# A change to a kernel

A Trainium2 kernel in raw Bass. Each change is traced through the code before it is run; then its result is given, and at the end why.

## The inputs

From the reference program:

~~~python
D_MODEL = 1024
BATCH = 1
SEQ = 256
DEPTH = 1
DEC_BATCH = 1
DEC_SEQ = 1024
PAST_LEN = 256
GRID_W = 64
HEAD_DIM = 64
D_A = 512
H_A = D_A // HEAD_DIM
D_B = 512
H_B = D_B // HEAD_DIM
R_DECAY = 64
R_ICLR = 64
R_GATE = 128
WIN_ROWS = 8
WIN_COLS = 16
D_FF = 2816
N_MOD = 6
D_IN = 3 * D_A + R_DECAY + R_ICLR + R_GATE + 3 * D_B + 2 * D_MODEL
EPS = 1e-6
GN_EPS = 64e-5
DECAY_SCALE = 0.606531
NEG_INF = -1e30
Q_BLOCK = 128
ATTN_SCALE = HEAD_DIM ** -0.5
kernel_name = "hybrid_rwkv7_natten_prefix_denoise_step"
_drawn_inputs = setup_inputs
def setup_inputs(seed: int = 0) -> dict:
    key = jax.random.key(seed)
    ks = jax.random.split(key, 31)
    nrm = lambda i, shape, scale=1.0: scale * jax.random.normal(ks[i], shape, jnp.float32)
    conv_center = jnp.array([0.0, 1.0, 0.0], jnp.float32)[None, :, None]
    return {
        'x_prompt': nrm(0, (BATCH, SEQ, D_MODEL)),
        'x_sample': nrm(1, (DEC_BATCH, DEC_SEQ, D_MODEL)),
        'c': nrm(2, (DEC_BATCH, D_MODEL)),
        'cache_k': nrm(3, (DEC_BATCH, DEPTH, H_B, PAST_LEN, HEAD_DIM)),
        'cache_v': nrm(4, (DEC_BATCH, DEPTH, H_B, PAST_LEN, HEAD_DIM)),
        'state_rwkv': nrm(5, (DEC_BATCH, DEPTH, 2, H_A, HEAD_DIM, HEAD_DIM), 0.5),
        'c_ctx': nrm(6, (D_MODEL,)),
        'norm1_g': 1.0 + nrm(7, (DEPTH, D_MODEL), 0.02),
        'norm2_g': 1.0 + nrm(8, (DEPTH, D_MODEL), 0.02),
        'w_ada': nrm(9, (DEPTH, D_MODEL, N_MOD * D_MODEL), 0.5 * D_MODEL ** -0.5),
        'b_ada': nrm(10, (DEPTH, N_MOD * D_MODEL), 0.01),
        'w_in': nrm(11, (DEPTH, D_MODEL, D_IN), D_MODEL ** -0.5),
        'conv_rkv': conv_center + nrm(12, (DEPTH, 3, 3 * D_A), 0.3),
        'decay_w0': nrm(13, (DEPTH, 2, D_A), 0.5),
        'decay_up': nrm(14, (DEPTH, 2, R_DECAY, D_A), 0.5 * R_DECAY ** -0.5),
        'iclr_a0': nrm(15, (DEPTH, 2, D_A), 0.5),
        'iclr_up': nrm(16, (DEPTH, 2, R_ICLR, D_A), 0.5 * R_ICLR ** -0.5),
        'gate_up': nrm(17, (DEPTH, R_GATE, D_A), R_GATE ** -0.5),
        'k_k': 0.85 + nrm(18, (DEPTH, D_A), 0.1),
        'k_a': 1.0 + nrm(19, (DEPTH, D_A), 0.1),
        'r_k': nrm(20, (DEPTH, H_A, HEAD_DIM), 0.5),
        'gn_w': 1.0 + nrm(21, (DEPTH, D_A), 0.02),
        'gn_b': nrm(22, (DEPTH, D_A), 0.01),
        'rel_bias': nrm(23, (DEPTH, H_B, 2 * WIN_ROWS - 1, 2 * WIN_COLS - 1), 0.5),
        'w_out_a': nrm(24, (DEPTH, D_A, D_MODEL), D_A ** -0.5),
        'w_out_b': nrm(25, (DEPTH, D_B, D_MODEL), D_B ** -0.5),
        'w_out': nrm(26, (DEPTH, D_MODEL, D_MODEL), D_MODEL ** -0.5),
        'w_ffn_up': nrm(27, (DEPTH, D_MODEL, 2 * D_FF), D_MODEL ** -0.5),
        'conv_ffn': conv_center + nrm(28, (DEPTH, 3, D_FF), 0.3),
        'w_ffn_down': nrm(29, (DEPTH, D_FF, D_MODEL), D_FF ** -0.5),
        'norm_f_g': 1.0 + nrm(30, (D_MODEL,), 0.02),
    }
def setup_inputs(seed=0):
    import zlib
    import numpy as np
    out = dict(_drawn_inputs(seed))
    spreads = {}
    factors = {'cache_k': 52.024,
     'cache_v': 43.92,
     'state_rwkv': 8.0,
     'norm2_g': 8.0,
     'k_k': 11.069,
     'gn_w': 33.308,
     'gn_b': 63.964,
     'rel_bias': 58.749,
     'norm_f_g': 2.749}
    for name, (base, spread) in spreads.items():
        noise = np.random.default_rng([zlib.crc32(name.encode()), seed]).standard_normal(out[name].shape)
        drawn = base * np.exp(spread * noise) if base else spread * noise
        out[name] = __import__('jax').numpy.asarray(drawn.astype(out[name].dtype))
    for name, factor in factors.items():
        out[name] = (out[name] * factor).astype(out[name].dtype)
    return out
~~~

## The kernel

This version passes the check below. Parts that the changes do not touch are left out, as marked.

~~~python
import concourse.bass as bass
from concourse import mybir
from concourse.alu_op_type import AluOpType as ALU
from contextlib import ExitStack, contextmanager
import numpy as np
F32 = mybir.dt.float32
F32R = mybir.dt.float32r
ACT = mybir.ActivationFunctionType
AX = mybir.AxisListType
P = 128
D = 1024
KB = D // P
CTX, LAT = 256, 1024
T = CTX + LAT
# ... lines 15 to 20 left out
ROWS = LAT // GRID
# ... lines 22 to 47 left out
        at, n = CONSTS[name]
# ... lines 49 to 60 left out
    before = [s < t, s > t]
# ... lines 62 to 76 left out
class Steps:
# ... lines 78 to 84 left out
    def link(self, ins):
        self.step(ins)
        self.settle()
    @contextmanager
    def loop(self, first, last, per):
        before = self.n
# ... lines 91 to 95 left out
def one_head(view, h):
    return view[64 * h:64 * h + 64]
def build(nc, dram):
    ctx = ExitStack()
    with ctx:
        def sem(name):
            return ctx.enter_context(nc.semaphore(name))
        WORDS = 53200
        MEMORY_AT = -(-nc.sbuf_base // 32) * 32
        placed = []
        PS = ctx.enter_context(nc.psum_tensor("PS", [P, 8, 512], F32))
        def view(at, *dims, dtype=F32):
            n = int(np.prod(dims))
            assert at + n <= WORDS, (at, dims)
            placed.append(nc.alloc_sbuf_tensor_at(f"buffer{len(placed)}", [P, n], dtype, offset=MEMORY_AT + 4 * at, align_bytes=4))
            v = placed[-1][:, :]
            if len(dims) == 2:
                v = v.rearrange("p (a b) -> p a b", b=dims[1])
            if len(dims) == 3:
                v = v.rearrange("p (a b c) -> p a b c", b=dims[1], c=dims[2])
            return v
        class Space:
            def __init__(self, at):
                self.at = at
            def __call__(self, *dims, dtype=F32):
                v = view(self.at, *dims, dtype=dtype)
# ... lines 122 to 126 left out
        mod = keep(48, 2)
# ... lines 128 to 151 left out
        RING = WORDS - 6 * KB * P
        ring = Space(RING)
        raw = [ring(KB, P) for _ in range(2)]
        hi, lo = [None, None], [None, None]
        for s in range(2):
            hi[s], lo[s] = ring(KB, P, dtype=F32R), ring(KB, P, dtype=F32R)
        s1 = Space(FREE)
        hH = s1(KB, T, dtype=F32R)
        ybT = s1(NP, T)
        AFTER_YB = s1.at
        LO_AT = AFTER_YB + 12 * T
        h_full = view(LO_AT, KB, T)
        hL = view(LO_AT, KB, T, dtype=F32R)
        UPPER = LO_AT + KB * T
        x10 = s1(TB, D)
        diag = s1(TB, P)
        sq = s1(2, D)
        assert s1.at <= LO_AT
        s2 = Space(AFTER_YB)
        qkv_lo = view(s2.at, 3, KB, P, dtype=F32R)
        qkv_ring = s2(3, KB, P)
        NU = 4 + ROWS
        qbd = s2(NU, P)
        kT = s2(T)
        vtok = s2(TB, P)
        vodd = s2(TB - 3, P)
        kctok = s2(2, P)
        kcT = s2(CTX)
# ... lines 180 to 185 stand in the diff
        rowstat = s2(3, 3)
        assert s2.at <= LO_AT
        s2 = Space(UPPER)
        pT = [pT, view(s2.at, 6, P)]
        val_T = s2(T)
        qkv_hi = s2(3, KB, P, dtype=F32R)
# ... lines 192 to 201 stand in the diff
        ada_in = [sem(f"ada_in{s}") for s in range(4)]
        ada_used = sem("ada_used")
        sumsq_done = sem("sumsq_done")
        diag_ready = sem("diag_ready")
        cond_ready = sem("cond_ready")
        mod_done = sem("mod_done")
        gsc_ready = sem("gsc_ready")
        h_done = sem("h_done")
        h_rounded, h_split = sem("h_rounded"), sem("h_split")
        qkv_split = sem("qkv_split")
        h_out_a, h_out_d = sem("h_out_a"), sem("h_out_d")
        act_steps, dve_steps, pool_steps = (sem(n) for n in ("act_steps", "dve_steps", "pool_steps"))
        qkv_in = [sem(f"qkv_in{s}") for s in range(3)]
        cache_in = [sem(f"cache_in{s}") for s in range(3)]
        proj_done = sem("proj_done")
        proj_out_a, proj_out_d = sem("proj_out_a"), sem("proj_out_d")
        vodd_in = sem("vodd_in")
        newkv_out = sem("newkv_out")
        scored = sem("scored")
        win_out, ctx_out = sem("win_out"), sem("ctx_out")
        max_ready, exp_done, recip_ready, p_ready = (sem(n) for n in ("max_ready", "exp_done", "recip_ready", "p_ready"))
        pt_done = sem("pt_done")
        pt_out_a, pt_out_d = sem("pt_out_a"), sem("pt_out_d")
        o_done, o_out = sem("o_done"), sem("o_out")
        zeroed = sem("zeroed")
        PROJ = 16
        PROJ_A, PROJ_D = 10, 6
        def unit_window(u):
            r = u - 4
            r0 = min(max(r - WIN_R // 2, 0), ROWS - WIN_R)
            return r0, (r0 - r + WIN_R - 1) * 64
        def unit_keys(u):
            if u < 4:
                return [(vtok, 0), (vtok, 1)]
            r0, _ = unit_window(u)
            src = [(vtok, 2 + r0 // 2 + b) for b in range(4)] if r0 % 2 == 0 else \
# ... lines 238 to 244 stand in the diff
        kk = s3(NP, T)
        KK_AT = LO_AT
        ya = s3(NP, T)
        assert s3.at == UPPER
        xwa = s3(T)
        SXG_AT = s3.at
        sxg = s3(T)
        assert s3.at <= RING
        codes = view(WORDS - 4 * NP * P, 2, 2, NP * P)
        w3 = Space(FREE + KB * T)
        ZP = T + 3
        zpad = w3(2, ZP)
        convt = w3(ZP - 2)
        w3 = Space(FREE + KB * T)
        kksq = w3(2, T)
        inv_tok = w3(TB, 8)
        norm8 = w3(T)
        sd_tok = view(WORDS - TB * 8, TB, 8)
        wk = Space(FREE)
        AR = wk(2, NP, 192)
        GB = wk(2, NP, 192)
        GK = wk(2, NP, 192)
        Bt = wk(2, NP, P)
        Kt = wk(2, NP, P)
        Vt = wk(2, NP, P)
        Q = wk(2, NP, P)
        S = wk(2, NP, P)
# ... lines 272 to 288 left out
        assert wk.at <= WORDS - 4 * NP * P, wk.at
# ... lines 290 to 322 left out
        hL4 = view(FREE + KB * T, KB, T, dtype=F32R)
        yb4 = view(KK_AT, NP, T)
        mix = view(FREE + 2 * KB * T, KB, T)
        mixL = view(FREE + 2 * KB * T, KB, T, dtype=F32R)
        assert FREE + 3 * KB * T == LO_AT
        gates = view(UPPER, 2, T)
        mixH = view(FREE, KB, T, dtype=F32R)
        x_again = view(FREE + KB * T, TB, D)
        X1_AT = KK_AT + 4
        x1 = view(X1_AT, KB, T)
        x1sq = view(UPPER + 4, T)
        x1sq_sum = view(UPPER + 4 + T, T)
        assert UPPER + 4 + 2 * T <= RING
        diag2 = view(FREE + 2 * KB * T, TB, P)
        h2H = view(FREE, KB, T, dtype=F32R)
        h2_scaled_x = view(FREE + KB * T, KB, T)
        h2L = view(FREE + KB * T, KB, T, dtype=F32R)
        s5 = Space(FREE + 2 * KB * T)
        factH = s5(3, T, dtype=F32R)
        factL = view(s5.at, 3, T, dtype=F32R)
# ... lines 343 to 348 left out
        y_tok = view(FREE, 4, D)
        y_sq = view(FREE + 4 * D, D)
        gain_f = view(FREE + 5 * D, D)
        tstat = view(FREE + 6 * D, 2, TB)
# ... lines 353 to 371 left out
        xt_done, xt_out, x1_out = (sem(n) for n in ("xt_done", "xt_out", "x1_out"))
        x1sq_ready, x1sq_added, ms_done, ms_ready, diag2_ready, rs_done, h2_scaled, h2_rounded, h2_ready = (
            sem(n) for n in ("x1sq_ready", "x1sq_added", "ms_done", "ms_ready", "diag2_ready", "rs_done", "h2_scaled",
                             "h2_rounded", "h2_ready"))
        u_copied, uconv_ready, gelu_ready, fact_ready, fact_rounded, fact_split, down_out = (
            sem(n) for n in ("u_copied", "uconv_ready", "gelu_ready", "fact_ready", "fact_rounded", "fact_split",
                             "down_out"))
        gain_in, yt_done, yss_ready, y_ready = (sem(n) for n in ("gain_in", "yt_done", "yss_ready", "y_ready"))
        y_stored = [sem(f"y_stored{s}") for s in range(4)]
        block = ctx.enter_context(nc.Block())
        @block.sync
        def _(sp):
            sp.dma_start(cst, dram["consts"]).then_inc(consts_in, 16)
            sp.dma_start(prm, dram["params"]).then_inc(consts_in, 16)
            sp.dma_start(cond_raw.rearrange("p c k -> p (c k)"), dram["cond"].to_broadcast([P, 2 * D])).then_inc(consts_in, 16)
            def load_first(q):
                if q >= 4:
                    sp.wait_ge(ada_used, 2 * q - 6)
                sp.dma_start(ada_first[:, q % 4, :].rearrange("p (a k) -> p a k", k=D),
                             dram["w_ada"][2 * q:2 * q + 2].rearrange("a p k -> p a k")).then_inc(ada_in[q % 4], 16)
            for q in range(2):
                load_first(q)
            for b in range(TB):
                sp.dma_start(x10[:, b, :], dram["x"][b]).then_inc(x_in[b], 16)
                if b in (3, 6):
# ... lines 397 to 405 stand in the diff
                for s, col in enumerate((B_Q, B_K, B_V)):
# ... lines 407 to 412 stand in the diff
                for hh in range(2):
                    rb = dram["rel"]
# ... lines 415 to 422 stand in the diff
                sp.dma_start(vodd[64:128, :, :], vtok[0:64, 3:3 + nodd, :]).then_inc(vodd_in, 16)
                sp.wait_ge(proj_out_d, i * PROJ_D + PROJ_D)
                sp.dma_start(dram["new_k"][bass.ds(i, 1)].rearrange("a b s c -> s (a b) c"), newk[:, :, :]).then_inc(newkv_out, 16)
                sp.dma_start(dram["new_v"][bass.ds(i, 1)].rearrange("a b s c -> s (a b) c"), vtok[:, 0:2, :]).then_inc(newkv_out, 16)
                if first:
                    sp.wait_ge(h_split, KB)
# ... lines 429 to 436 stand in the diff
            def load_tile(s, src, split=None):
                if split is not None:
                    sp.wait_ge(w_split, split)
                sp.dma_start(raw[s].rearrange("p k n -> p (k n)"), src).then_inc(w_in[s], 16)
            def w_in_block(idx):
                return dram["w_in"][bass.ds(idx, 1)].rearrange("a p n -> p (a n)")
            sp.wait_ge(proj_done, (NP - 1) * PROJ + 1 + 12)
            for s in range(2):
                load_tile(s, w_in_block(s))
            sp.wait_ge(o_out, NP * 2 * NU)
            sp.dma_start(dram["yb_kept"], ybT.rearrange("p j t -> p (j t)")).then_inc(yb_kept, 16)
            with sp.Fori(1, RKV_TILES // 2) as i:
                for s in range(2):
                    load_tile(s, w_in_block(i * 2 + s), i * 2 + (s - 1))
            sp.wait_ge(w_used, RKV_TILES)
            sp.dma_start(codes[:, :, :, :].rearrange("p q d n -> p (q d n)"), dram["codes"]).then_inc(state_in, 16)
            sp.wait_ge(z_out, 14)
            sp.dma_start(dram["sxg_kept"], sxg).then_inc(sxg_kept, 16)
            sp.wait_ge(si_zeroed, 1)
            for d in range(2):
                for h in range(2):
                    sp.dma_start(SI[64 * h:64 * h + 64, d, :, 64 * h:64 * h + 64],
                                 dram["state"][d, :, 64 * h:64 * h + 64, :].rearrange("j v k -> v j k")).then_inc(state_in, 16)
            for d in range(2):
                sp.wait_ge(fin_read, d + 1)
                for h in range(2):
                    sp.dma_start(dram["new_state"][d, :, 64 * h:64 * h + 64, :].rearrange("j v k -> v j k"),
# ... lines 464 to 467 left out
            sp.dma_start(gate_w, dram["gate_up"]).then_inc(gate_in, 16)
            sp.dma_start(sxg, dram["sxg_kept"]).then_inc(gate_in, 16)
            sp.dma_start(yb4.rearrange("p j t -> p (j t)"), dram["yb_kept"]).then_inc(yb_again, 16)
            def load_mix(n, first):
                for q, (gate, out) in enumerate(((B_GA, "w_oa"), (B_GB, "w_ob"))):
# ... lines 473 to 475 left out
                    sp.dma_start(raw[1][:, 0:NP, :].rearrange("p k n -> p (k n)"),
                                 dram[out][bass.ds(n, 1)].rearrange("a p n -> p (a n)")).then_inc(w_in[1], 16)
# ... lines 478 to 480 left out
            for n in range(KB):
                if n == 1:
                    sp.wait_ge(mix_mm, 2 * KB)
                load_tile(n % 2, dram["w_o"][n], WO_TILE + n - (0 if n < 2 else 1))
                if n == 1:
                    sp.wait_ge(w_used, WO_TILE)
                    for b in range(TB):
                        sp.dma_start(x_again[:, b, :], dram["x"][b]).then_inc(x_in[b], 16)
            def load_up(i, odd):
                tile, _ = up_at(i, odd)
                for s in range(2):
                    load_tile(s, dram["w_up"][bass.ds(i * 2 + (odd + s * FB), 1)].rearrange("a p n -> p (a n)"), tile + (s - 1))
            def load_down(i):
                tile, _ = down_at(i)
                for s in range(2):
                    load_tile(s, dram["w_down"][bass.ds(i * 2 + (s - 2), 1)].rearrange("a p n -> p (a n)"), tile + (s - 1))
# ... lines 497 to 504 left out
            sp.dma_start(gain_f, dram["norm_f"].to_broadcast([P, D])).then_inc(gain_in, 16)
            for b in range(TB):
                sp.wait_ge(y_ready, b + 1)
                sp.dma_start(dram["y"][b], y_tok[:, b % 4, :]).then_inc(y_stored[b % 4], 16)
# ... lines 509 to 513 left out
        def _(pe):
# ... lines 515 to 523 left out
                    if k >= 2:
                        pe.wait_ge(h_out_a if g == 1 else h_out_d, (k - 1) if g == 1 else 2 * (k - 2) + (1 if g == 0 else 2))
                    for b in range(t0 // P, (t0 + n) // P):
                        ins = mm(PS[:, bank, b * P - t0:b * P - t0 + P], x10[:, b, k * P:(k + 1) * P], diag[:, b, :],
                                 start=True, stop=True)
                    ins.then_inc(h_done, 1)
            pe.wait_ge(h_out_a, KB)
            pe.wait_ge(h_out_d, 2 * KB)
            pe.wait_ge(h_split, KB)
            pe.wait_ge(mod_done, 1)
            mm(PS[:, 0, 0:64], ident, ident[:, 0:64], start=True, stop=True).then_inc(proj_done, 1)
            mm(PS[:, 0, 0:64], ident, ident[:, 0:64], start=True, stop=True).then_inc(o_done, 1)
            def attention(i):
                def project(s, g):
                    t0, n = SEGS[g]
                    for k in range(KB):
                        ins = split_mm(PS[:, (0, 3, 2)[s] + g, 0:n], qkv_hi[:, s, k, :], qkv_lo[:, s, k, :],
                                       hH[:, k, t0:t0 + n], hL[:, k, t0:t0 + n], k == 0, k == KB - 1)
                    return ins
                pe.wait_ge(qkv_split, i * 3 + 1)
                for g in range(3):
                    ins = project(0, g)
                    ins.then_inc(proj_done, 1)
                pe.wait_ge(qkv_split, i * 3 + 2)
                for g in range(3):
# ... lines 549 to 554 stand in the diff
                pe.wait_ge(cache_in[0], i * 16 + 16)
                pe.wait_ge(proj_out_a, i * PROJ_A + 2)
                for b in range(2):
                    ins = pe.transpose(PS[:, 1, b * P:(b + 1) * P], kctok[:, b, :], ident)
                ins.then_inc(proj_done, 1)
                pe.wait_ge(qkv_split, i * 3 + 3)
                for n, (bank, ready, at) in enumerate([(2, proj_out_a, i * PROJ_A + 3), (3, proj_out_d, i * PROJ_D + 1),
                                                       (4, proj_out_d, i * PROJ_D + 2)]):
                    pe.wait_ge(ready, at)
                    project(2, n).then_inc(proj_done, 1)
                pe.wait_ge(proj_out_d, i * PROJ_D + 3)
                for b in range(2):
                    ins = pe.transpose(PS[:, 5, b * P:(b + 1) * P], kT[:, b * P:(b + 1) * P], ident)
                ins.then_inc(proj_done, 1)
                pe.wait_ge(proj_out_a, i * PROJ_A + 7)
                for n in range(3):
                    for b in range(4 * n, min(4 * n + 4, TB)):
                        ins = pe.transpose(PS[:, 2 + n, (b % 4) * P:(b % 4 + 1) * P], val_T[:, b * P:(b + 1) * P], ident)
                    ins.then_inc(proj_done, 1)
                pe.wait_ge(proj_out_a, i * PROJ_A + PROJ_A)
                pe.wait_ge(proj_out_d, i * PROJ_D + PROJ_D)
                pe.wait_ge(cache_in[1], i * 16 + 16)
                for t in range(NU + 3):
                    if t < NU:
                        u, bank = t, 2 * (t % 2)
                        if u >= 2:
                            pe.wait_ge(ctx_out, i * NU + (u - 1))
# ... lines 582 to 589 left out
                    if 2 <= t < NU + 2:
                        u = t - 2
                        nb = 2 if u < 4 else 6
                        pe.wait_ge(p_ready, i * NU + u + 1)
                        if u >= 1:
                            pe.wait_ge(pt_out_a, i * NU + u)
# ... lines 596 to 602 left out
                    if t >= 3:
                        u = t - 3
                        nb = 2 if u < 4 else 6
                        pe.wait_ge(pt_out_a, i * NU + u + 1)
                        if u >= 4:
                            pe.wait_ge(pt_out_d, i * ROWS + (u - 3))
                        if u >= 1:
                            pe.wait_ge(o_out, i * 2 * NU + 2 * u)
# ... lines 611 to 614 left out
                        ins.then_inc(o_done, 1)
                pe.wait_ge(o_out, i * 2 * NU + 2 * NU)
            with pe.Fori(0, NP) as i:
                attention(i)
            pe.wait_ge(o_out, NP * 2 * NU)
# ... lines 620 to 669 left out
            def code_products(e, at):
                for q in range(2):
                    for j in range(NP):
                        ins = mm(PS[:, 0, (q * NP + j) * C:(q * NP + j + 1) * C], codes[:, q, e, j * P:(j + 1) * P],
                                 xwa[:, bass.ds(at, C)], start=True, stop=True)
# ... lines 675 to 738 left out
            def seq_y(n, d, half):
# ... lines 740 to 742 left out
                for j in (2 * half, 2 * half + 1):
# ... lines 744 to 747 left out
                if half == 1:
                    ins.then_inc(y_done, 1)
            def seq_state(n, d, half):
                for j in (2 * half, 2 * half + 1):
# ... lines 752 to 754 left out
                if half == 1:
# ... lines 756 to 782 left out
            for half in range(2):
                seq_y(NUNIT - 1, 1, half)
                seq_state(NUNIT - 1, 1, half)
# ... lines 786 to 969 left out
        def _(act):
            A = Steps(act, act_steps)
            act.wait_ge(consts_in, 48)
            A.link(act.activation(cond_sig, cond_raw, ACT.Sigmoid))
# ... lines 974 to 979 left out
            act.activation(tokstat[:, 1, :], tokstat[:, 0, :], ACT.Sqrt, bias=eps_c[:, 0:1], scale=1.0 / D) \
# ... lines 981 to 986 left out
            for k in range(KB):
                act.wait_ge(h_done, 3 * k + 2)
                act.activation(h_full[:, k, 256:768], PS[:, 3 * (k % 2) + 1, :], ACT.Identity,
                               bias=mod[:, k, 1:2], scale=gsc1[:, k, 1:2]).then_inc(h_out_a, 1)
# ... lines 991 to 993 left out
            def attention(i):
# ... lines 995 to 1011 left out
                for t in range(NU + 3):
                    if t < NU:
                        u, bank = t, 2 * (t % 2)
                        act.wait_ge(scored, i * NU + u + 1)
                        if u >= 3:
                            act.wait_ge(pt_done, i * NU + u - 2)
                        act.activation(scr[:, u % 3, 512:768], PS[:, bank + 1, 0:256], ACT.Copy, scale=SCALE) \
                            .then_inc(ctx_out, 1)
                    if 1 <= t <= NU:
                        u = t - 1
                        lo = 512 if u < 4 else 0
                        act.wait_ge(recip_ready, i * NU + u + 1)
                        act.activation(scr[:, u % 3, lo:768], scr[:, u % 3, lo:768], ACT.Copy,
                                       scale=rowstat[:, u % 3, 2:3]).then_inc(p_ready, 1)
                    if 2 <= t < NU + 2:
                        u = t - 2
                        nb = 2 if u < 4 else 4
                        act.wait_ge(pt_done, i * NU + u + 1)
                        if u >= 2:
                            act.wait_ge(o_done, i * NU + u)
                        act.activation(pT[u % 2][:, 0:nb, :].rearrange("p b n -> p (b n)"), PS[:, 4, 0:nb * P], ACT.Copy) \
                            .then_inc(pt_out_a, 1)
                    if t < NU:
                        u = t
                        lo = 512 if u < 4 else 0
                        act.wait_ge(max_ready, i * NU + u + 1)
# ... lines 1038 to 1089 left out
            def act_values(n, e, at):
                if not (isinstance(n, int) and n == 0):
                    act.wait_ge(tr_done, n * 3)
                A.step(act.activation(BD_V[0:64, :, 0:64], vT[0:64, :, bass.ds(at, C)], ACT.Copy))
                act.activation(BD_V[64:128, :, 64:128], vT[64:128, :, bass.ds(at, C)], ACT.Copy).then_inc(vt_ready, 1)
# ... lines 1095 to 1194 left out
            act.activation(tokstat[:, 0, :], PS[:, 6, 0:TB], ACT.Sqrt, bias=eps_c[:, 0:1], scale=1.0 / D).then_inc(ms_ready, 1)
            for g, (t0, m) in enumerate(SEGS):
                c = 0 if g == 0 else 1
                for k in range(KB):
                    act.wait_ge(h2_scaled, g * KB + k + 1)
                    act.activation(h2H[:, k, t0:t0 + m], h2_scaled_x[:, k, t0:t0 + m], ACT.Identity,
                                   bias=mod[:, 24 + k, c:c + 1]).then_inc(h2_rounded, 1)
# ... lines 1202 to 1225 left out
            for b in range(TB):
# ... lines 1227 to 1229 left out
                else:
                    act.wait_ge(yss_ready, 2 * b)
                banks = PS[:, 2 * (b % 4):2 * (b % 4) + 2, :].rearrange("p a n -> p (a n)")
                act.activation(y_sq, banks, ACT.Square, accum_out=tstat[:, 0, b:b + 1]).then_inc(yss_ready, 1)
                act.wait_ge(yss_ready, 2 * b + 1)
                act.activation(tstat[:, 1, b:b + 1], tstat[:, 0, b:b + 1], ACT.Sqrt, bias=eps_c[:, 0:1], scale=1.0 / D) \
                    .then_inc(yss_ready, 1)
        @block.vector
        def _(dve):
            V = Steps(dve, dve_steps)
            stt, tt, ts = dve.scalar_tensor_tensor, dve.tensor_tensor, dve.tensor_scalar
            dve.memset(eps_c[:, 0:1], EPS).then_inc(zeroed, 1)
            V.step(dve.memset(eps_c[:, 1:2], GN_EPS))
            dve.wait_ge(act_steps, 1)
            tt(silu, cond_sig, cond_raw, ALU.mult).then_inc(cond_ready, 1)
            dve.wait_ge(cond_ready, 1)
            def ada_product(dst, c, src, spare):
                return dve.tensor_tensor_reduce(spare, src, silu[:, c, :], 1.0, 0.0, ALU.mult, ALU.add, dst[:, c:c + 1])
            for n in range(ADA_FIRST):
                if n == 11:
                    dve.wait_ge(sumsq_done, TB + 1)
                    V.link(dve.reciprocal(tokstat[:, 1, :], tokstat[:, 1, :]))
                    for b in range(TB):
                        ts(diag[:, b, :], ident, tokstat[:, 1, b:b + 1], None, ALU.mult).then_inc(diag_ready, 1)
# ... lines 1254 to 1261 stand in the diff
            def scale_with_gain(dst, blk, gain, ev):
                V.link(ts(dst[:, :, :], mod[:, blk:blk + KB, :], 1.0, None, ALU.add))
                tt(dst[:, :, :], dst[:, :, :], par(gain).unsqueeze(2).to_broadcast([P, KB, 2]), ALU.mult) \
                    .then_inc(ev, 1)
            mod_blocks(0, ADA_FIRST)
            dve.wait_ge(mod_done, 1)
            scale_with_gain(gsc1, 8, "norm1", gsc_ready)
            dve.wait_ge(gsc_ready, 1)
            def rest_of_h(k):
                dve.wait_ge(h_rounded, k + 1)
                tt(hL[:, k, :], h_full[:, k, :], hH[:, k, :], ALU.subtract).then_inc(h_split, 1)
            for k in range(KB):
                for g in (0, 2):
                    t0, n = SEGS[g]
                    dve.wait_ge(h_done, 3 * k + g + 1)
                    c = 0 if g == 0 else 1
                    ts(h_full[:, k, t0:t0 + n], PS[:, 3 * (k % 2) + g, 0:n], gsc1[:, k, c:c + 1], mod[:, k, c:c + 1],
                       ALU.mult, ALU.add).then_inc(h_out_d, 1)
                if k >= 1:
# ... lines 1281 to 1286 stand in the diff
                for n, (bank, d0, nd) in enumerate([(6, 0, 8), (0, 8, 7)]):
                    dve.wait_ge(proj_done, i * PROJ + 1 + 7 + n)
                    part = bias[:, d0:d0 + nd, :]
                    V.link(tt(part, PS[:, bank, 0:nd * 64].rearrange("p (d c) -> p d c", c=64),
                              win_ok.unsqueeze(1).to_broadcast([P, nd, 64]), ALU.mult))
                    tt(part, part, win_neg.unsqueeze(1).to_broadcast([P, nd, 64]), ALU.add).then_inc(proj_out_d, 1)
                dve.wait_ge(proj_done, i * PROJ + 1 + 13)
                dve.wait_ge(newkv_out, i * 32 + 16)
                dve.tensor_copy(newk[:, :, :].rearrange("p b n -> p (b n)"), PS[:, 5, 0:256]).then_inc(proj_out_d, 1)
                dve.wait_ge(proj_out_d, i * PROJ_D + PROJ_D)
                for t in range(NU + 3):
                    if 1 <= t <= NU:
                        u = t - 1
                        dve.wait_ge(exp_done, i * NU + u + 1)
                        dve.reciprocal(rowstat[:, u % 3, 2:3], rowstat[:, u % 3, 1:2]).then_inc(recip_ready, 1)
                    if t < NU:
                        u, bank = t, 2 * (t % 2)
                        lo = 512 if u < 4 else 0
                        dve.wait_ge(ctx_out, i * NU + u + 1)
                        if u >= 4:
                            _, b0 = unit_window(u)
                            stt(scr[:, u % 3, 0:512], PS[:, bank, :], SCALE,
                                bias[:, b0 // 64:b0 // 64 + 8, :].rearrange("p d c -> p (d c)"), ALU.mult, ALU.add) \
                                .then_inc(win_out, 1)
                            dve.wait_ge(win_out, i * ROWS + u - 3)
                        if u >= 3:
                            dve.wait_ge(p_ready, i * NU + u - 2)
                        dve.tensor_reduce(rowstat[:, u % 3, 0:1], scr[:, u % 3, lo:768], AX.X, ALU.max, negate=True) \
                            .then_inc(max_ready, 1)
                    if 2 <= t < NU + 2:
                        u = t - 2
                        if u >= 4:
                            dve.wait_ge(pt_done, i * NU + u + 1)
                            dve.wait_ge(o_done, i * NU + u)
                            dve.tensor_copy(pT[u % 2][:, 4:6, :].rearrange("p b n -> p (b n)"), PS[:, 5, 0:256]).then_inc(pt_out_d, 1)
                    if t >= 3:
                        u = t - 3
                        dve.wait_ge(o_done, i * NU + u + 2)
                        for h in range(2):
# ... lines 1326 to 1341 stand in the diff
            mod_blocks(ADA_FIRST, 48)
            dve.wait_ge(mod_done, 2)
            scale_with_gain(gsc2, 32, "norm2", gsc_ready)
            dve.wait_ge(gsc_ready, 2)
            def conv_taps(name, idx, tap):
                at = PARAMS[name][0]
                return prm[:, bass.ds(idx * 3 + (at + tap), 1)]
            def conv(idx, s):
                dve.wait_ge(z_out, idx + 1)
                V.link(ts(convt, zpad[:, s % 2, 1:ZP - 1], conv_taps("conv_rkv", idx, 1), None, ALU.mult))
                V.link(stt(convt, zpad[:, s % 2, 0:ZP - 2], conv_taps("conv_rkv", idx, 0), convt, ALU.mult, ALU.add))
                dst = rkv[:, bass.ds(idx, 1), :].rearrange("p a t -> p (a t)")
                V.step(stt(dst[:, 0:CTX], zpad[:, s % 2, 2:CTX + 2], conv_taps("conv_rkv", idx, 2), convt[:, 0:CTX],
                           ALU.mult, ALU.add))
                stt(dst[:, CTX:T], zpad[:, s % 2, CTX + 3:ZP], conv_taps("conv_rkv", idx, 2), convt[:, CTX + 1:T + 1],
                    ALU.mult, ALU.add).then_inc(conv_done, 1)
                dve.wait_ge(conv_done, idx + 1)
            for s in range(4):
                conv(s, s)
            with V.loop(1, 3, 12) as i:
                for s in range(4):
                    conv(i * 4 + s, s)
            dve.wait_ge(w_used, RKV_TILES)
            dve.wait_ge(h_kept, 32)
            for j in range(NP):
                ts(kk[:, j, :], kTr[:, j, :], par("k_k", j), None, ALU.mult).then_inc(kkraw_ready, 1)
            dve.wait_ge(norm_ready, 1)
            V.link(ts(inv_tok, inv_tok, 1e-12, None, ALU.max))
# ... lines 1370 to 1385 left out
            def decay_sums(n, e, at):
# ... lines 1387 to 1389 left out
                V.link(dve.tensor_tensor_scan(out.rearrange("p j t -> p (j t)"), RESET, sg.rearrange("p j t -> p (j t)"),
# ... lines 1391 to 1393 left out
                else:
                    V.link(tt(e0, cs[:, :, C - 1:C].to_broadcast([P, NP, C]), cs, ALU.subtract))
                    tt(e1, e0, sg, ALU.add).then_inc(e_ready, 1)
                V.link(stt(TMP, SG[:, 1, :, :], -1.0, par("k_a").unsqueeze(2).to_broadcast([P, NP, C]), ALU.add, ALU.mult))
                V.link(stt(TMP, TMP, 1.0, kTr[:, :, bass.ds(at, C)], ALU.add, ALU.mult))
            def key_operands(n, e):
# ... lines 1400 to 1403 left out
                for h in range(2):
                    r, c = slice(64 * h, 64 * h + 64), slice(64 * h, 64 * h + 64)
                    V.step(tt(BD_B[r, :, c], BK[r, :, :], PX[r, 2, :, :], ALU.mult))
                    V.step(tt(BD_K[r, :, c], TMP[r, :, :], PX[r, 2, :, :], ALU.mult))
            def operands(n, e, at):
                for h in range(2):
                    r, c = slice(64 * h, 64 * h + 64), slice(64 * h, 64 * h + 64)
                    V.step(stt(AR[r, e, :, c], kk[r, :, bass.ds(at, C)], -1.0, PX[r, 0, :, :], ALU.mult, ALU.mult))
                V.step(tt(AR[:, e, :, P:192], rT[:, :, bass.ds(at, C)], PX[:, 1, :, :], ALU.mult))
                end = C - 1 if e == 0 else 0
                dve.tensor_copy(PEND[:, e, :].unsqueeze(2), PX[:, 1, :, end:end + 1]).then_inc(front_done, 1)
                V.settle()
            def dve_half(n, d, seq, front, y_at):
                e = 1 - d
                for q, dst in enumerate((GB, GK)):
# ... lines 1419 to 1422 left out
                    if q == 0:
                        dve.wait_ge(gram_out, n * 4 + 2)
                        V.link(tt(Q[:, d, :, :], GB[:, d, :, 0:P],
# ... lines 1426 to 1442 left out
            def dve_seq(n, d, at):
                dve.wait_ge(y_done, n + 1)
                yc = ya[:, :, bass.ds(at, C)]
# ... lines 1446 to 1448 left out
                V.link(tt(s, s, PS[:, 6, :].rearrange("p (j v) -> p j v", v=P), ALU.add))
# ... lines 1450 to 1464 left out
            with V.loop(1, NC_CTX, OPS_PAIR) as i:
# ... lines 1466 to 1470 left out
            with V.loop(NC_CTX + 1, NC - 1, OPS_PAIR) as i:
# ... lines 1472 to 1489 left out
            for j in range(NP):
# ... lines 1491 to 1495 left out
                V.link(stt(ya[:, j, :], ya[:, j, :], par("gn_b", j), vT[:, j, :], ALU.add, ALU.add))
# ... lines 1497 to 1502 left out
            def mix_products(n, meanwhile=()):
                out = mix[:, bass.ds(n, 1), :].rearrange("p a t -> p (a t)")
                for q, dst in enumerate((out, gates[:, 1, :])):
# ... lines 1506 to 1510 left out
                    for g, (t0, m) in enumerate(SEGS):
                        ins = tt(dst[:, t0:t0 + m], gates[:, q, t0:t0 + m], PS[:, 3 + g, 0:m], ALU.mult)
                        if g < 2:
                            V.step(ins)
# ... lines 1515 to 1521 left out
            with V.loop(1, KB - 1, 4) as n:
# ... lines 1523 to 1526 left out
            for n in range(KB):
                dve.wait_ge(w_used, WO_TILE + n + 1)
                for g, (t0, m) in enumerate(SEGS):
                    c = 0 if g == 0 else 1
                    ts(x1[:, n, t0:t0 + m], PS[:, 3 * (n % 2) + g, 0:m], mod[:, 16 + n, c:c + 1], None, ALU.mult) \
# ... lines 1532 to 1537 left out
            V.link(dve.reciprocal(tokstat[:, 1, :], tokstat[:, 0, :]))
# ... lines 1539 to 1543 left out
            for at in range(len(parts) + LAG):
# ... lines 1545 to 1551 left out
                if at >= LAG:
# ... lines 1553 to 1556 left out
                    stt(h2L[:, k, t0:t0 + m], h2_scaled_x[:, k, t0:t0 + m], mod[:, 24 + k, c:c + 1],
                        h2H[:, k, t0:t0 + m], ALU.add, ALU.subtract).then_inc(h2_ready, 1)
            def ffn_values(i, odd, slot):
# ... lines 1560 to 1565 left out
                V.link(ts(u, upad[:, odd, 1:ZP - 1], conv_taps("conv_ffn", f, 1), None, ALU.mult))
                V.link(stt(u, upad[:, odd, 0:ZP - 2], conv_taps("conv_ffn", f, 0), u, ALU.mult, ALU.add))
                V.link(stt(u[:, 0:CTX], upad[:, odd, 2:CTX + 2], conv_taps("conv_ffn", f, 2), u[:, 0:CTX],
# ... lines 1569 to 1573 left out
                for g, (t0, m) in enumerate(SEGS):
                    ins = tt(fact[:, slot, t0:t0 + m], u[:, t0:t0 + m], PS[:, 3 + g, 0:m], ALU.mult)
                    if g < 2:
                        V.step(ins)
                    else:
                        ins.then_inc(fact_ready, 1)
            def ffn_adds(i):
                _, used = down_at(i)
                for n in range(KB):
# ... lines 1583 to 1585 left out
                    for g, (t0, m) in enumerate(SEGS):
                        c = 0 if g == 0 else 1
                        ins = stt(x1[:, n, t0:t0 + m], PS[:, 3 * (n % 2) + g, 0:m], mod[:, 40 + n, c:c + 1],
                                  x1[:, n, t0:t0 + m], ALU.mult, ALU.add)
                        if g < 2:
                            V.step(ins)
# ... lines 1592 to 1594 left out
                ffn_values(i, 0, even_slot)
                ffn_adds(i)
                ffn_values(i, 1, 0)
            dve.wait_ge(pad_zeroed, 2)
            ffn_values(0, 0, 1)
            ffn_values(0, 1, 0)
            ffn_turn(1, 2)
            ffn_turn(2, 1)
            with V.loop(1, (NG - 1) // 2, 52) as j:
                ffn_turn(j * 2 + 1, 2)
                ffn_turn(j * 2 + 2, 1)
            ffn_adds(NG)
            dve.wait_ge(down_out, NG * KB)
            dve.wait_ge(gain_in, 16)
            for b in range(TB):
                dve.wait_ge(yss_ready, 2 * b + 2)
                V.link(dve.reciprocal(tstat[:, 1, b:b + 1], tstat[:, 1, b:b + 1]))
                if b >= 4:
                    dve.wait_ge(y_stored[b % 4], 16 * (b // 4))
                banks = PS[:, 2 * (b % 4):2 * (b % 4) + 2, :].rearrange("p a n -> p (a n)")
                stt(y_tok[:, b % 4, :], banks, tstat[:, 1, b:b + 1], gain_f, ALU.mult, ALU.mult).then_inc(y_ready, 1)
        @block.gpsimd
        def _(pool):
            G = Steps(pool, pool_steps)
            pool.wait_ge(h_done, 3 * KB)
# ... lines 1620 to 1626 stand in the diff
                    pool.tensor_tensor(qkv_lo[:, s, :, :], qkv_ring[:, s, :, :], qkv_hi[:, s, :, :],
                                       ALU.subtract).then_inc(qkv_split, 1)
            def split_tile(s, loads, used, src=None):
                src = raw[s] if src is None else src
                pool.wait_ge(w_in[0 if src is raw[0] else 1], loads * 16)
                if used is not None:
                    pool.wait_ge(w_used, used)
                G.link(pool.tensor_tensor(hi[s], src, ones_tile, ALU.mult))
                pool.tensor_tensor(lo[s], src, hi[s], ALU.subtract).then_inc(w_split, 1)
            pool.wait_ge(ada_used, 48)
            for s in range(2):
                split_tile(s, 1, None)
            pool.wait_ge(yb_kept, 16)
            pool.memset(zpad[:, :, :], 0.0).then_inc(pad_zeroed, 1)
            with G.loop(1, RKV_TILES // 2, 2) as i:
                for s in range(2):
                    split_tile(s, i + 1, i * 2 + (s - 1))
            pool.wait_ge(w_used, RKV_TILES)
            pool.wait_ge(h_kept, 32)
            pool.memset(SI[:, :, :, :], 0.0).then_inc(si_zeroed, 1)
            pool.memset(ya[:, :, :], 0.0).then_inc(scan_zeroed, 1)
            pool.wait_ge(kk_ready, 3 * NP)
            pool.memset(AR[:, :, :, :], 0.0).then_inc(scan_zeroed, 1)
            for bd in (BD_B, BD_K, BD_V):
                G.step(pool.memset(bd, 0.0))
# ... lines 1652 to 1657 left out
            def pool_keys(n, at):
# ... lines 1659 to 1661 left out
                pool.tensor_tensor(BK, kk[:, :, bass.ds(at, C)], SG[:, 1, :, :], ALU.mult).then_inc(bk_ready, 1)
# ... lines 1663 to 1686 left out
            h_again_from = dram["h_kept"].rearrange("p (k t) -> p k t", t=T)
# ... lines 1688 to 1748 left out
def kernel(**inputs):
# ... lines 1750 to 1752 left out
    one = {k: a[k][0] for k in ("w_ada", "b_ada", "w_in", "conv_rkv", "decay_w0", "decay_up", "iclr_a0", "iclr_up",
# ... lines 1754 to 1762 left out
        at, n = PARAMS[name]
# ... lines 1764 to 1778 left out
    ins = {
        "consts": constants(),
        "params": params,
        "x": np.concatenate([a["x_prompt"][0], a["x_sample"][0]]).reshape(TB, P, D),
        "w_ada": one["w_ada"].T.reshape(48, P, D),
        "cond": np.concatenate([a["c_ctx"], a["c"][0]]).reshape(1, 2 * D),
# ... lines 1785 to 1792 left out
        "norm_f": a["norm_f_g"].reshape(1, D),
# ... lines 1794 to 1798 left out
    outs = {"y": (TB, P, D), "new_k": (NP, 2, P, P), "new_v": (NP, 2, P, P), "new_state": (2, NP, P, HD)}
    nc = _bacc.Bacc("TRN2", target_bir_lowering=False, num_devices=1)
    arrays, dram = {}, {}
    for name, v in ins.items():
        arrays[f"in_{name}"] = np.ascontiguousarray(v)
        dram[name] = nc.dram_tensor(f"in_{name}", v.shape, mybir.dt.from_np(v.dtype), kind="ExternalInput").ap()
    for name, shape in outs.items():
        dram[name] = nc.dram_tensor(f"out_{name}", shape, F32, kind="ExternalOutput").ap()
    dram["start"] = nc.dram_tensor("start", (1, 64), F32).ap()
    dram["h_kept"] = nc.dram_tensor("h_kept", (P, 2 * KB * T), F32).ap()
    dram["sxg_kept"] = nc.dram_tensor("sxg_kept", (P, T), F32).ap()
    dram["yb_kept"] = nc.dram_tensor("yb_kept", (P, NP * T), F32).ap()
    build(nc, dram)
    r = _run(nc, [arrays], core_ids=[0]).results[0]
    y = r["out_y"].reshape(1, T, D)
# ... lines 1814 to 1817 left out
~~~

## The check

Each version is built for the chip and then run in the instruction-level simulator with its race detector on. The run must end, and the outputs must be finite and agree with the reference within bounds. A version can fail by a data race, a semaphore race, a deadlock, NaN or inf, wrong values, a read of memory that it has not written, or a refusal by the build. The simulator fills memory that was never written with NaN and refuses most reads of bytes that still belong to an earlier tile.

## Change 1, to the kernel above

~~~diff
--- before.py
+++ after.py
@@ -180,6 +180,7 @@
         vctok = s2(2, P)
         bias_flipped = s2(NDR, 64)
         bias = s2(NDR, 64)
+        SCR_AT = s2.at
         scr = s2(3, 768)
         pT = s2(6, P)
         newk = s2(2, P)
@@ -192,10 +193,10 @@
         assert s2.at <= WORDS - 4 * D
         ada_first = view(LO_AT, 4, 2 * D)
         cond_raw = view(LO_AT + 8 * D, 2, D)
-        ada_ring = view(WORDS - 4 * D, 2, D)
+        ada_ring = [view(WORDS - 4 * D, D), view(WORDS - 3 * D, D), view(SCR_AT, D), view(SCR_AT + D, D)]
         silu = view(WORDS - 2 * D, 2, D)
         mod_pair = view(LO_AT - 16, 8, 2)
-        ada_products = [view(UPPER, D), view(s2.at - 3 * KB * P, D)]
+        ada_spare = view(UPPER, D)
         cond_sig = view(UPPER + D, 2, D)
         consts_in = sem("consts_in")
         x_in = [sem(f"x_in{b}") for b in range(TB)]
@@ -238,7 +239,6 @@
                   [(vodd, (r0 - 1) // 2 + b) for b in range(4)]
             return src + [(vctok, 0), (vctok, 1)]
         ADA_FIRST, ADA_PAIR = 16, 8
-        ADA_AT = 3
         s3 = Space(AFTER_YB)
         rkv = s3(12, T)
         rT, kTr, vT = rkv[:, 0:4, :], rkv[:, 4:8, :], rkv[:, 8:12, :]
@@ -397,9 +397,10 @@
                     load_first(b // 3 + 1)
             for q in range(4, ADA_FIRST // 2):
                 load_first(q)
-            def load_ada(n, s):
-                sp.wait_ge(ada_used, n - 1)
-                sp.dma_start(ada_ring[:, s, :], dram["w_ada"][bass.ds(n, 1)].rearrange("a p n -> p (a n)")).then_inc(ada_in[s], 16)
+            def load_ada(i, s):
+                sp.wait_ge(ada_used, i * ADA_PAIR + (ADA_FIRST + s - 3))
+                sp.dma_start(ada_ring[s % 4], dram["w_ada"][bass.ds(i * ADA_PAIR + (ADA_FIRST + s), 1)]
+                             .rearrange("a p n -> p (a n)")).then_inc(ada_in[s % 4], 16)
             sp.wait_ge(h_done, 3 * KB)
             sp.dma_start(dram["start"], ident[0:1, 0:64]).then_inc(newkv_out, 16)
             def attention(i, first=False):
@@ -407,6 +408,8 @@
                     sp.wait_ge(proj_done, i * PROJ + 1)
                     sp.dma_start(qkv_ring[:, s].rearrange("p k n -> p (k n)"),
                                  dram["w_in"][bass.ds(i + col, 1)].rearrange("a p n -> p (a n)")).then_inc(qkv_in[s], 16)
+                for s in range(2):
+                    load_ada(i, s)
                 sp.wait_ge(o_done, i * NU + 1)
                 sp.dma_start(kctok, dram["ck"][bass.ds(i, 1)].rearrange("a b s c -> s (a b) c")).then_inc(cache_in[0], 16)
                 sp.dma_start(vctok, dram["cv"][bass.ds(i, 1)].rearrange("a b s c -> s (a b) c")).then_inc(cache_in[1], 16)
@@ -415,8 +418,8 @@
                     win = rb[bass.ds(i * (2 * NDR * NDC) + hh * NDR * NDC, 1)]
                     src = bass.AP(win.tensor, win.offset, [[1, 64], [NDC, NDR], [1, 64]])
                     sp.dma_start(one_head(bias_flipped, hh), src).then_inc(cache_in[2], 16)
-                for s in range(2):
-                    load_ada(i * ADA_PAIR + (ADA_FIRST + s), s)
+                for s in range(2, ADA_PAIR):
+                    load_ada(i, s)
                 sp.wait_ge(proj_out_a, i * PROJ_A + PROJ_A)
                 nodd = TB - 3
                 sp.dma_start(vodd[0:64, :, :], vtok[64:128, 2:2 + nodd, :]).then_inc(vodd_in, 16)
@@ -429,8 +432,6 @@
                     for part, kept in enumerate((hH, hL)):
                         sp.dma_start(dram["h_kept"][:, part * KB * T:(part + 1) * KB * T],
                                      kept.bitcast(F32).rearrange("p k t -> p (k t)")).then_inc(h_kept, 16)
-                for s in range(2, ADA_PAIR):
-                    load_ada(i * ADA_PAIR + (ADA_FIRST + s), s % 2)
             attention(0, first=True)
             with sp.Fori(1, NP) as i:
                 attention(i)
@@ -549,6 +550,7 @@
                     ins = project(1, g)
                     ins.then_inc(proj_done, 1)
                 pe.wait_ge(cache_in[2], i * 32 + 32)
+                pe.wait_ge(ada_used, i * ADA_PAIR + (ADA_FIRST + ADA_PAIR))
                 mm(PS[:, 6, 0:512], flip, bias_flipped[:, 0:8, :], start=True, stop=True).then_inc(proj_done, 1)
                 pe.wait_ge(proj_out_a, i * PROJ_A + 1)
                 mm(PS[:, 0, 0:448], flip, bias_flipped[:, 8:NDR, :], start=True, stop=True).then_inc(proj_done, 1)
@@ -1254,8 +1256,8 @@
                 q, half = n // 2, ada_first[:, n // 2 % 4, n % 2 * D:(n % 2 + 1) * D]
                 if n % 2 == 0:
                     dve.wait_ge(ada_in[q % 4], 16 * (q // 4 + 1))
-                V.link(ada_product(mod[:, n, :], 0, half, ada_products[0]))
-                ada_product(mod[:, n, :], 1, half, ada_products[0]).then_inc(ada_used, 1)
+                V.link(ada_product(mod[:, n, :], 0, half, ada_spare))
+                ada_product(mod[:, n, :], 1, half, ada_spare).then_inc(ada_used, 1)
                 dve.wait_ge(ada_used, n + 1)
             def mod_blocks(a, b):
                 tt(mod[:, a:b, :], mod[:, a:b, :], par("b_ada")[:, a:b].unsqueeze(2).to_broadcast([P, b - a, 2]), ALU.add).then_inc(mod_done, 1)
@@ -1281,6 +1283,14 @@
                     rest_of_h(k - 1)
             rest_of_h(KB - 1)
             def attention(i):
+                dve.wait_ge(o_done, i * NU + 1)
+                for s in range(ADA_PAIR):
+                    dve.wait_ge(ada_in[s % 4], i * 32 + (32 + (s // 4 + 1) * 16))
+                    spare = PS[:, 6:8, :].rearrange("p a n -> p (a n)")
+                    V.link(ada_product(mod_pair[:, s, :], 0, ada_ring[s % 4], spare))
+                    ada_product(mod_pair[:, s, :], 1, ada_ring[s % 4], spare).then_inc(ada_used, 1)
+                    dve.wait_ge(ada_used, i * ADA_PAIR + (ADA_FIRST + s + 1))
+                V.link(dve.tensor_copy(mod[:, bass.ds(i * ADA_PAIR + ADA_FIRST, ADA_PAIR), :], mod_pair))
                 for g, (t0, n) in enumerate(SEGS):
                     dve.wait_ge(proj_done, i * PROJ + 1 + 4 + g)
                     dve.tensor_copy(kT[:, t0:t0 + n], PS[:, 3 + g, 0:n]).then_inc(proj_out_d, 1)
@@ -1326,16 +1336,6 @@
                             dst = ybT[:, bass.ds(i, 1), u * 64:(u + 1) * 64].rearrange("p a t -> p (a t)")
                             dve.tensor_copy(dst[64 * h:64 * h + 64], PS[64 * h:64 * h + 64, 6, 64 * h:64 * h + 64]) \
                                 .then_inc(o_out, 1)
-                    if ADA_AT <= t < ADA_AT + 2 * ADA_PAIR:
-                        s, c = (t - ADA_AT) // 2, (t - ADA_AT) % 2
-                        if c == 0:
-                            dve.wait_ge(ada_in[s % 2], i * (ADA_PAIR // 2 * 16) + (32 + (s // 2 + 1) * 16))
-                            V.link(ada_product(mod_pair[:, s, :], 0, ada_ring[:, s % 2, :], ada_products[1]))
-                        else:
-                            ada_product(mod_pair[:, s, :], 1, ada_ring[:, s % 2, :], ada_products[1]) \
-                                .then_inc(ada_used, 1)
-                            dve.wait_ge(ada_used, i * ADA_PAIR + (ADA_FIRST + s + 1))
-                V.link(dve.tensor_copy(mod[:, bass.ds(i * ADA_PAIR + ADA_FIRST, ADA_PAIR), :], mod_pair))
             with V.loop(0, NP, 3 + ADA_PAIR) as i:
                 attention(i)
             dve.wait_ge(ada_used, 48)
@@ -1620,7 +1620,6 @@
             pool.wait_ge(consts_in, 48)
             G.link(pool.memset(qbd[:, :, :], 0.0))
             with G.loop(0, NP, 3) as i:
-                pool.wait_ge(ada_used, i * ADA_PAIR + ADA_FIRST)
                 for s in range(3):
                     pool.wait_ge(qkv_in[s], i * 16 + 16)
                     G.link(pool.tensor_tensor(qkv_hi[:, s, :, :], qkv_ring[:, s, :, :], ones_tile, ALU.mult))
~~~

### Trace

1. The diff, in order:
   - `SCR_AT` names the start of `scr`.
   - `ada_ring` becomes four slots: two at `WORDS - 4 * D` and `WORDS - 3 * D`, two inside `scr`. `ada_spare` stays at UPPER and the second product buffer goes. `ADA_AT` goes.
   - `load_ada(i, s)` gets the wait `i * ADA_PAIR + (ADA_FIRST + s - 3)` and semaphore `ada_in[s % 4]`.
   - Loads 0 and 1 move ahead of the `o_done` wait, and loads 2 to 7 follow the bias loads.
   - PE gains a wait on `ada_used` before the bank 6 bias matmul.
   - DVE runs all eight product pairs at the head of `attention`, with the discarded output in PSUM banks 6 and 7. The interleaved products go.
   - Pool loses its `ada_used` wait.

2. Space. In words from AFTER_YB: qkv_ring 3072, qbd 20*128 gives 5632, kT 6912, vtok 8192, vodd 9088, kctok 9344, kcT 9600, vctok 9856, bias_flipped 10816, bias 11776. So `scr` covers 11776 to 14080, which is 2304 words. Slots 2 and 3 take 2048 of them and stay inside `scr`. Slots 0 and 1 are the words of the old two-slot ring, and `silu` still begins at `WORDS - 2 * D`. No allocation grows.

3. Does a load overwrite a slot that is still being read? Product s of trip i leaves `ada_used` at 8i+17+s. Load s waits for 8i+13+s, which is the value after product s-4.
   - Trip 0: load 4 waits for 17, after product 0 on the same slot; load 7 waits for 20, after product 3.
   - Trip 1: load 0 waits for 21, which is the value after product 4 of trip 0, the last user of slot 0.
   - Trip 3: load 7 waits for 44, after product 3 of that trip.
   
   Slot reuse is ordered.

4. The counts on `ada_in`. The first phase loads q = 0 to 7 on q % 4, so each semaphore reaches 32. Each trip adds 32 to each. DVE waits for 32i+48 when s is below 4 and for 32i+64 otherwise; on trip 3 these are 144 and 160. Could two DMAs in flight share a semaphore, the hazard the Trainium skill's DMA page warns of? Load s+4 is issued only after product s, which itself waited for load s in full. On trip 0, loads 0 to 3 wait for 13 to 16, and the last first-phase products on those semaphores leave 10, 12, 14 and 16. Every wait therefore sees one source.

5. Loads 0 and 1 now go out before `o_done`. Their bytes at `WORDS - 4 * D` lie above everything bounded by `assert s2.at <= WORDS - 4 * D`, and below `silu`. The previous readers are covered by step 3. The ring's `hi[0]` and `lo[0]` share these words, but Pool first writes them after `pool.wait_ge(ada_used, 48)`, when every product has ended.

6. Slots 2 and 3 land in `scr`. SP issues them after `sp.wait_ge(o_done, i * NU + 1)`.
   - Trip 0: these words overlap `sq` (11520 to 13568). The squares ended before `sumsq_done`, diag and the h matmuls, and SP has waited for `h_done`, 24.
   - Trip 1: the value 21 needs all 20 output matmuls. Each follows its pT evacuation, its transposes and its `p_ready`; the max, exp and normalising accesses to `scr` stand behind the same chain.
   
   The old contents are dead on both trips.

7. The other side: can scores enter `scr` while weights are still read there? The first writer of a trip is ACT's `scr[:, u % 3, 512:768]` after `scored`, i*NU+1. PE reaches scoring only after its own earlier `pe.wait_ge(ada_used, i * ADA_PAIR + (ADA_FIRST + ADA_PAIR))`, 24 on trip 0 and 48 on trip 3. All eight products are over by then.

8. PSUM banks 6 and 7. The h matmuls use 0 to 5. Projections use 0 to 2, 3 to 5 and 2 to 4, cached keys bank 1, new keys bank 5, transposed probabilities banks 4 and 5. Scores use `bank` and `bank + 1` with bank 0 or 2. Bank 6 holds head outputs and the first bias part. Previous head outputs by PE are complete at DVE's `o_done` wait, and the bias matmul is held by the new PE wait. The printed attention lines show no user of bank 7. Some PE and ACT lines are left out; the printed evacuations agree with this map. The collision rule of the Trainium skill's PSUM page is met.

9. Bank 6 within DVE: trip i-1 ends with `tensor_copy` reads of bank 6 that increment `o_out`, and trip i starts writing bank 6 with no `o_out` wait. The `V.link` that used to close the trip is now near its head. Is that a hazard? It is a read followed by a write. The Trainium skill says DVE is strict FIFO and that the next op starts after the pipe drains; its same-engine warning covers a read of freshly written data, while here the bytes were read first. `V.loop` internals are left out. A small doubt remains about the checker, though the printed lines show no value at risk.

10. Legality of the product output: fp32, 1024 elements, `[P, 1024]` like the source and `silu[:, c, :]`. DVE may write 4-byte types to PSUM, and both inputs are in SBUF on partition 0. The first product is linked and the second waited through `ada_used`, so repeated writes of the spare are ordered. `mod_pair` is complete before its copy, and the copy is linked before the next trip rewrites it.

11. Pool's removed wait kept `qkv_hi` off the old second product buffer, which is gone. On trip 0 `cond_sig`, UPPER+1024 to UPPER+3072, overlaps `qkv_hi` from UPPER+1280. Its last read precedes `cond_ready`, the first products and the h work, and Pool waits `h_done`, 3 * KB. `ada_spare` ends at UPPER+1024, below `qkv_hi`. On later trips `qkv_in` follows SP's `proj_done` wait, so PE has finished with the tiles. Nothing else relied on that wait.

12. Deadlock? SP needs PE's `o_done` from the previous trip, then only DVE products. DVE needs the same `o_done` and the loads. PE stops at the bias matmul until value 8i+24, with q and k projections needing Pool and SP's earlier qkv loads only. SP's `proj_out_a` wait comes later than load 7. On trip 0 `o_done` is 1 from the dummy matmul. No cycle forms. The DVE step count per trip is 8 product links, 2 bias links and 1 copy, which is the declared 11.

13. Weighing: every slot, count and bank closes. The riskiest new access is the product write into bank 6, closed against PE by `dve.wait_ge(o_done, i * NU + 1)` on one side and `pe.wait_ge(ada_used, ...)` on the other. The residual doubt is the same-engine read then write of step 9. The forecast is a pass.

Verdict before the run: it passes the check (chance of passing: 85 in 100).

### Result

The version failed with a data race.

~~~text
RaceCondition: Single-core race (core 0)
WRITE(PS) without proper synchronization with prior op READ(PS) which is DVE instruction #257, but this WRITE is only synchronized with DVE instructions through #256.
Prior Instruction I-8623 : DVE TensorCopy out=[dt.float32@buffer14_63_set:R[DVE_tmp_8628][[5120, 64], [1, 64]]] in=[dt.float32@PS_set+3072:[[4096, 64], [1, 64]]]  update:S[o_out]++1
Current Instruction I-7969 : DVE TENSOR_TENSOR_REDUCE wait:S[ada_in0]>=R[DVE_tmp_7966] out=[dt.float32@PS_set+3072:[[4096, 128], [1, 1024]], dt.float32@buffer45_94_set:[[16, 128], [1, 1]]] in=[dt.float32@buffer40_89_set:[[1024, 128], [1, 1024]], dt.float32@buffer44_93_set:[[2048, 128], [1, 1024]], 0, 1] isa_opcode=174 verify=True op_name=TENSOR_TENSOR_REDUCE rd1_en=True subdim=0 shape=CustomDveShape.TTSS imm2=0.0 row=1 perf_max=0 stateful=False 
~~~

## Trying a fix

Step 9 found it. I-8623, DVE #257, is the previous trip's `dve.tensor_copy` from PS+3072, bank 6, raising `o_out`; I-7969 is the next trip's first product, writing 1024 words there. Its ordering reaches only #256, because the closing `V.link` moved. An `o_out` wait must close each trip.

~~~diff
--- before.py
+++ after.py
@@ -1339,4 +1339,5 @@
             with V.loop(0, NP, 3 + ADA_PAIR) as i:
                 attention(i)
+                dve.wait_ge(o_out, i * 2 * NU + 2 * NU)
             dve.wait_ge(ada_used, 48)
             mod_blocks(ADA_FIRST, 48)
~~~

Each trip makes 2 * NU = 40 increments of `o_out`, so the wait for 40, 80, 120 and 160 covers both final copies before the next product writes bank 6. PE already waits for these values. The increments come from DVE's earlier copies, so no deadlock forms, and the declared 11 steps do not change. Bank 7, `scr`, `ada_in` and `mod_pair` close as traced. The left-out lines leave a small risk of a hidden second race. Chance of passing: 88 in 100.

The patched version passed the check.

The run confirms that an `o_out` wait closes the race and the check found no second fault behind it; the patched version was not run on a chip. The patch cures the fault, giving up only the overlap of the last copies with what DVE does next. "An `o_out` wait must close each trip" is too strong: a wait for `i * 2 * NU` before the first product would also order the pair.

## Why change 1 failed

Between a DVE read and a later DVE write of the same bytes the check requires a wait that covers the read or an explicit drain; queue order does not count, as the run's message shows. Before the change the products' spare output lay in SBUF, in `ada_products[1]`, so none of them wrote bank 6. Harm on a chip is open: the Trainium skill's VectorE page measures same-engine read-after-write, and says that a next op which is not held starts earlier.

The trace in hindsight. Step 9 went wrong. It had the pair, then closed it with FIFO order and the drain, although the same VectorE page says that an unheld op starts earlier.

The printed waits show the gap. On trip 1 DVE waits for `o_done` 21, the last output matmul of trip 0. PE issued that matmul for u = 19 after waiting for `o_out` 38, while a trip makes 40 increments, so the two copies of u = 19 stay uncovered. The `ada_in` wait adds nothing: SP issues load 0 after `proj_done` 17 and `ada_used` 21, and both come before those copies. PE waits for all 40 after its unit loop; DVE did not, and the patched version makes it do so.

Step 8 counted bank 6 as met after checking only other engines, and step 13 reduced an uncovered pair to a residual doubt. The slot and count arithmetic of steps 2 to 4 recounts correctly.

To carry over. When a write moves onto bytes that the same engine read earlier, in PSUM or in SBUF, compute which of those reads the waits before the write really cover, here 38 of 40. Do not close the pair by queue order alone.
